# A change to a kernel

A Trainium2 kernel in raw Bass. Each change is traced through the code before it is run; then its result is given, and at the end why.

## The inputs

From the reference program:

~~~python
D_MODEL = 1024
BATCH = 1
SEQ = 256
DEPTH = 2
D_FF = 2816
RWKV_HEADS = 8
RWKV_HEAD_DIM = 64
RWKV_WIDTH = RWKV_HEADS * RWKV_HEAD_DIM
RWKV_DECAY_RANK = 32
RWKV_A_RANK = 32
RWKV_GATE_RANK = 96
MLSTM_HEADS = 4
MLSTM_HEAD_DIM = 128
MLSTM_WIDTH = MLSTM_HEADS * MLSTM_HEAD_DIM
MLSTM_CONV = 4
MLSTM_CHUNK = 128
RWKV_COLS = 3 * RWKV_WIDTH + RWKV_DECAY_RANK + RWKV_A_RANK + RWKV_GATE_RANK
MLSTM_COLS = 4 * MLSTM_WIDTH + 2 * MLSTM_HEADS
GATE_COLS = 2 * D_MODEL
N_IN = RWKV_COLS + MLSTM_COLS + GATE_COLS
RMS_EPS = 1e-6
RWKV_GN_EPS = 64e-5
MLSTM_NORM_EPS = 1e-5
L2_EPS = 1e-12
kernel_name = 'hybrid_rwkv7_mlstm_macaron_adaln'
~~~

The reference program's inputs, by name, type and shape:

~~~text
x: float32 [1, 256, 1024]
c: float32 [1, 1024]
ada_w: float32 [2, 1024, 9216]
ada_b: float32 [2, 9216]
norm_g: float32 [2, 3, 1024]
ffn_w_in: float32 [2, 2, 1024, 5632]
ffn_w_out: float32 [2, 2, 2816, 1024]
mix_w_in: float32 [2, 1024, 5800]
rwkv_mu: float32 [2, 1696]
rwkv_w0: float32 [2, 512]
rwkv_w_up: float32 [2, 32, 512]
rwkv_a0: float32 [2, 512]
rwkv_a_up: float32 [2, 32, 512]
rwkv_g_up: float32 [2, 96, 512]
rwkv_k_k: float32 [2, 512]
rwkv_k_a: float32 [2, 512]
rwkv_r_k: float32 [2, 8, 64]
rwkv_ln_g: float32 [2, 512]
rwkv_ln_b: float32 [2, 512]
mlstm_conv_w: float32 [2, 4, 1024]
mlstm_conv_b: float32 [2, 1024]
mlstm_gate_b: float32 [2, 8]
mlstm_ln_g: float32 [2, 512]
branch_w_rwkv: float32 [2, 512, 1024]
branch_w_mlstm: float32 [2, 512, 1024]
mix_w_out: float32 [2, 1024, 1024]
final_g: float32 [1024]
~~~

## The kernel

This version passes the check below. Parts that the changes do not touch are left out, as marked.

~~~python
from contextlib import ExitStack
import numpy as np
import concourse.bass as bass
from concourse import mybir
F32 = mybir.dt.float32
ALU = mybir.AluOpType
ACT = mybir.ActivationFunctionType
AXX = mybir.AxisListType.X
P = 128
D = 1024
KT = D // P
T = 256
# ... lines 13 to 15 left out
NC = FF // P
SLOTS = 4
SLOT = 3 * D
# ... lines 19 to 45 left out
U_GATES = NC + N_PROJ
U_BRANCH = U_GATES + KT
U_OUT = U_BRANCH + 4
N_MIX = N_PROJ + KT + 4 + 4
# ... lines 50 to 53 left out
    slots, last, held, had = [], [-SLOTS + s for s in range(SLOTS)], [], []
# ... lines 55 to 61 left out
        last[slot] = u
# ... lines 63 to 69 left out
def gate_steps(place):
    first = 0
    for name, n in GATE_PLACES:
        if name == place:
            return range(first, first + n)
        first += n
# ... lines 76 to 88 left out
SEVEN_BEFORE = {}
# ... lines 90 to 108 left out
class Steps:
# ... lines 110 to 116 left out
    def step(self, label=None, layer=None):
        self.count += 1
        if label is not None:
            key = (self.layer if layer is None else layer, label)
            assert key not in self.labels, key
            self.labels[key] = self.count
        return self.sem, 1
    def close(self):
        self.numbers[self.name] = self.labels
    def at(self, l, label):
        if self.known is None:
            return self.sem, 1
        return self.sem, self.known[(l, label)]
    def last(self, l=None):
        return self.sem, self.count
def trunk(nc, numbers, x_in, c_in, ada_w, ada_b, norm_g, ffn_w_in, ffn_w_out, mix_w_in, rwkv_mu, rwkv_w0,
          rwkv_w_up, rwkv_a0, rwkv_a_up, rwkv_g_up, rwkv_k_k, rwkv_k_a, rwkv_r_k, rwkv_ln_g, rwkv_ln_b,
          conv_w, conv_b, gate_b, mlstm_ln_g, branch_r, branch_m, w_out, final_g, out):
    with ExitStack() as ctx:
# ... lines 136 to 139 left out
        def view(flat, *shape):
            names = "abcd"[:len(shape)]
            return flat.rearrange("p (" + " ".join(names) + ") -> p " + " ".join(names),
                                  **dict(zip(names, shape)))
        x = sb("x", [P, KT, T])
        xn = sb("xn", [P, TT, D])
        hT = sb("hT", [P, KT, T])
        ring = sb("ring", [P, SLOTS, SLOT])
# ... lines 148 to 153 left out
        gate_c = sb("gate_c", [P, KT])
        shift_c = sb("shift_c", [P, KT])
        scale_c = sb("scale_c", [P, KT])
        cond = sb("cond", [P, KT])
        final_c = sb("final_c", [P, KT])
# ... lines 159 to 190 left out
        arena = sb("arena", [P, 16128])
        taken = [0]
        def carve(*shape):
            size = int(np.prod(shape))
            flat = arena[:, taken[0]:taken[0] + size]
# ... lines 196 to 201 left out
        parts = carve(8, P)
# ... lines 203 to 214 left out
        layer_sets = [[group_set(set_0), group_set(ring[:, held, :])] for held in HELD]
# ... lines 216 to 229 left out
        m_t = carve(8, 4, 64)
        m_n = carve(3, 8, 64)
        p2, p2t, xt = (carve(8, 64) for n in range(3))
        uz = carve(8, P)
        qt = carve(4, P)
        gt_s = carve(4, 64)
        s_s = carve(4, 64)
# ... lines 237 to 242 stand in the diff
        y_tmp = layer_sets[0][0][2]
        branch_gates = view(ada_stage[:, :, :, :].rearrange("p a b c -> p (a b c)"), KT, 2, T)
        merged = view(xn[:, :, :].rearrange("p a b -> p (a b)"), KT, T)
        yn_r = xn[:, :, 0:512]
        yn_m = xn[:, :, 512:1024]
        ps = ctx.enter_context(nc.psum_tensor("ps", [P, 8, 512], F32))
        def quad(b):
            return view(ps[:, b, :], 4, P)
        def duo(b):
            return view(ps[:, b, :], 2, T)
        slot_full = [sem(f"slot_full{s}") for s in range(SLOTS)]
        slot_free = sem("slot_free")
# ... lines 255 to 270 left out
        PE = Steps("pe_done", numbers, sem("pe_done"))
        DV = Steps("dve_done", numbers, sem("dve_done"))
        AC = Steps("act_done", numbers, sem("act_done"))
        PO = Steps("pool_done", numbers, sem("pool_done"))
        def slot_of(l, use):
            return RING[l * USES + use][0]
        def t_sums_done(l, name):
            return 4 * (1 + [(None, "start"), (0, "mixer"), (0, "half 1"), (1, "mixer")].index((l, name)))
        def landed(l, use):
            u = l * USES + use
            return slot_full[RING[u][0]], 16 * sum(FILL[n % USES] for n in range(u + 1) if RING[n][0] == RING[u][0])
        def freed(l, use):
            return slot_free, RING[l * USES + use][1] + 1
# ... lines 284 to 293 left out
        def _(sp):
            def chunk(l, half, c):
                use = half * (NC + N_MIX) + c
                slot, col = slot_of(l, use), c * P
                if l or use >= SLOTS:
                    sp.wait_ge(*freed(l, use))
                win = ffn_w_in[l:l + 1, half, :, :].rearrange("a (k p) (g n) -> p (a k) g n", p=P, g=2)
                for g in range(2):
                    sp.dma_start(view(ring[:, slot, 0:2048], 8, 2, P)[:, :, g, :], win[:, :, g, col:col + P])\
                      .then_inc(slot_full[slot], 16)
                sp.dma_start(view(ring[:, slot, 2048:3072], 1, D),
# ... lines 305 to 314 left out
            for l in range(DEPTH):
# ... lines 316 to 318 left out
                for b, pieces in enumerate(PROJ):
                    use = NC + b
                    sp.wait_ge(*freed(l, use))
                    dst = view(ring[:, slot_of(l, use), 0:8 * WIDE[b]], 8, WIDE[b])
                    for col, width, at in pieces:
                        sp.dma_start(dst[:, :, at:at + width], win[:, :, col:col + width])\
                          .then_inc(slot_full[slot_of(l, use)], 16)
                for ct in range(KT):
                    use = U_GATES + ct
                    slot = slot_of(l, use)
                    sp.wait_ge(*freed(l, use))
                    for n, col in enumerate((C_GR, C_GM)):
                        sp.dma_start(view(ring[:, slot, n * 1024:n * 1024 + 1024], 8, P),
                                     win[:, :, col + ct * P:col + ct * P + P]).then_inc(slot_full[slot], 16)
                for n in range(4):
                    use = U_BRANCH + n
                    slot, cols = slot_of(l, use), slice(n % 2 * 512, n % 2 * 512 + 512)
                    sp.wait_ge(*freed(l, use))
                    if use == HELD_TO:
                        sp.wait_ge(*DV.at(l, "qt 1"))
                    sp.dma_start(view(ring[:, slot, 0:2048], 4, 512),
                                 (branch_m, branch_r)[n // 2][ll, :, cols].rearrange("a (k p) n -> p (a k) n", p=P))\
                      .then_inc(slot_full[slot], 16)
                for n in range(4):
                    use = U_OUT + n
                    slot = slot_of(l, use)
                    sp.wait_ge(*freed(l, use))
                    sp.dma_start(view(ring[:, slot, 0:2048], 8, 256),
# ... lines 347 to 356 left out
        def _(po):
# ... lines 358 to 372 left out
            for n, value in enumerate((RMS_EPS, GN_EPS, ML_EPS, float(np.log(2.0 ** 8)))):
# ... lines 374 to 418 left out
            for l in range(DEPTH):
                for half in range(2):
                    for n, (layer, col) in enumerate(ada_blocks(l, half)):
                        for h in range(UNITS):
                            u = (ADA_BEFORE[l, half] + n) * UNITS + h
                            po.wait_ge(ada_done, 4 * units_summed(u - 2))
                            if half and n == 0:
                                po.wait_ge(*DV.at(l, "merge 3"))
# ... lines 427 to 429 left out
        def _(ac):
            def act(out_, in_, func, label=None, **kw):
                nc.scalar.activation(out_, in_, func, **kw).then_inc(*AC.step(label))
# ... lines 433 to 450 left out
            def ffn(l, half, before):
                nc.scalar.preload_act_table(ACT.Silu)
                for c in range(NC):
# ... lines 454 to 467 left out
                    if seven(l, half, c):
                        ac.wait_ge(bank_ready, SEVEN_BEFORE[l, half, c] + 1)
                        nc.scalar.activation(parts[:, 7, :], ps[:, base(c), 0:P], ACT.Copy).then_inc(first_copied, 1)
# ... lines 471 to 478 left out
            def params_of(l, first=0, end=N_PARAM_DMAS):
# ... lines 480 to 505 left out
                for dst, src in params[first:end]:
                    ac.dma_start(dst, src).then_inc(params_full, 16)
            for t in range(TT):
                for n in range(2):
                    ac.wait_ge(*PE.at(None, f"x turned {t} {n}"))
                    act(x[:, 4 * n:4 * n + 4, t * P:t * P + P], quad(2 * t + n), ACT.Copy, f"x {t} {n}")
# ... lines 512 to 517 left out
            for n in range(2):
                ac.wait_ge(*PE.at(None, f"row {n}"))
                act(xn[0:1, n, 0:BLOCK], ps[0:1, n, :], ACT.Copy, f"row {n}")
            ac.wait_ge(*DV.at(None, "factors start"))
            modulated(None, "start")
            for l in range(DEPTH):
# ... lines 524 to 529 left out
                def raw_tiles(first, bank, label):
                    ac.wait_ge(*PE.at(l, label))
                    act(raw[:, first:first + 2, 1:T + 1], duo(bank), ACT.Copy, label)
                def conv_tiles(first, bank, label):
                    ac.wait_ge(*PE.at(l, label))
                    act(conv_in[:, first:first + 2, 3:T + 3], duo(bank), ACT.Copy, label)
                def gates(place):
                    for s in gate_steps(place):
                        if s % 16 == 15:
                            ct = s // 16
                            ac.wait_ge(*PE.at(l, f"gates {ct}"))
                            act(branch_gates[:, ct], duo(GATE_BANK[ct]), ACT.Sigmoid, f"gates {ct}")
                def sigmoids(g):
                    ac.wait_ge(*PE.at(l, f"up {g}"))
                    for n, (dst, rows) in enumerate(((sw, RB_W0), (aa, RB_A0))):
                        for q in range(2):
                            p = 2 * g + q
                            act(dst[:, q, :], duo(6 + n)[:, q, :], ACT.Sigmoid, f"sigmoids {g}" if n and q else None,
# ... lines 548 to 568 left out
                act(raw_g[:, 1:T + 1], ps[0:96, 1, 256:512], ACT.Copy, "low rank")
# ... lines 570 to 574 left out
                act(R[:, li, :], ps[0:4, 5, 0:256], ACT.Copy)
                act(R[:, fp, :], ps[0:4, 4, 0:256], ACT.Copy, "i f")
# ... lines 577 to 607 left out
                act(sig_o[:, 0:2, :], duo(0), ACT.Sigmoid, "o 0")
                ac.wait_ge(*PE.at(l, "k turned"))
                for h in range(NH):
                    act(wk[:, h, :], quad(6)[:, h, :], ACT.Copy, "wk" if h == 3 else None,
                        scale=cols_m[:, 16 + h:17 + h])
                for b in range(2):
                    ac.wait_ge(*PE.at(l, f"state {b}"))
                    act(c_aug[:, 2 * b:2 * b + 2, :], duo(4 + b)[:, :, 0:129], ACT.Copy, f"state {b}")
                ac.wait_ge(*PE.at(l, "o 1"))
                act(sig_o[:, 2:4, :], duo(1), ACT.Sigmoid, "o 1")
# ... lines 618 to 621 left out
                for g in range(2):
# ... lines 623 to 625 left out
                    for name, dst, bank in (("v", v_tm, 0), ("a", az, 2), ("b", b_tm, 1), ("k", k_tm, 3)):
                        ac.wait_ge(*PE.at(l, f"turned {name} {g}"))
                        if name == "a":
                            act(az[:, :, 0:64], view(ps[:, bank, :], 8, 64), ACT.Copy, f"turned a {g}")
                        else:
                            act(dst[:, :, :, :], view(ps[:, bank, :], 2, 2, P), ACT.Copy, f"turned {name} {g}")
                    gates(f"masks {g} b")
                    def copy(label, dst, bank):
                        for n in range(2):
                            four = slice(4 * n, 4 * n + 4)
                            ac.wait_ge(*PE.at(l, f"{label} {g} {n}"))
                            act(dst[:, four, :], view(ps[:, 3 * n + bank, 0:256], 4, 64), ACT.Copy, f"{label} {g} {n}")
# ... lines 638 to 642 left out
                    act(az[:, :, 64:128], view(ps[:, 1, :], 8, 64), ACT.Copy, f"z0 {g}")
# ... lines 644 to 652 left out
                    for n in range(2):
                        ac.wait_ge(*PE.at(l, f"uz {g} {n}"))
                        act(uz[:, 4 * n:4 * n + 4, :], quad(3 * n), ACT.Copy, f"uz {g} {n}")
                    ac.wait_ge(*PE.at(l, f"h {g}"))
                    h_c = h_s.rearrange("p (q c) n -> p c q n", q=2)
                    act(h_c[:, 0::2], view(ps[:, 4, 0:256], 2, 2, 64), ACT.Copy)
                    act(h_c[:, 1], view(ps[:, 5, 0:128], 2, 64), ACT.Copy, f"h {g}")
                    gates(f"y {g} a")
                    gates(f"y {g} b")
                    gates(f"y {g} c")
# ... lines 663 to 668 stand in the diff
                if l + 1 == DEPTH:
                    ac.dma_start(rows_c[:, :], final_g.rearrange("(k p) -> k p", p=P)).then_inc(g_full, 16)
                ffn(l, 1, (l, "mixer"))
                if l + 1 < DEPTH:
                    scaled_ahead(l, "half 1")
                    root(l, "half 1")
                    modulated(l, "half 1")
# ... lines 676 to 688 left out
        def _(dv):
            V = nc.vector
            def link(l, ins, label=None):
                ins.then_inc(*DV.step(label))
                dv.wait_ge(*DV.last(l))
            def free(ins, label=None):
                ins.then_inc(*DV.step(label))
# ... lines 696 to 716 left out
            def factors(l, name, gate, shift, factor, gain_rows):
                if gate is not None:
                    free(V.tensor_scalar(gate_c[:, :], mod[:, gate:gate + 8], factor, factor, ALU.mult, ALU.add),
                         f"gate {name}")
                if shift is not None:
# ... lines 722 to 726 left out
            def modulated(l, name):
# ... lines 728 to 730 left out
                for b in range(1, 4):
                    two, k = slice(2 * b, 2 * b + 2), 2 * b + 1
                    free(V.tensor_tensor(hT[:, two, :], x[:, two, :],
                                         rs[:, :].unsqueeze(1).broadcast_to([P, 2, T]), ALU.mult),
# ... lines 735 to 742 left out
                    free(V.tensor_tensor(hT[:, two, :], x[:, two, :], x[:, two, :], ALU.mult))
                dv.wait_ge(*DV.last())
                for b in range(1, 4):
                    if b > 1:
                        dv.wait_ge(*AC.at(l, f"squares {name} {b}"))
                    link(l, V.tensor_tensor(hT[:, 0:2, :], hT[:, 0:2, :], hT[:, 2 * b:2 * b + 2, :], ALU.add),
                         f"squares {name}" if b == 3 else None)
# ... lines 750 to 759 stand in the diff
                for b in range(4):
                    residual_part(l, name, b)
            def ffn(l, half, before):
                for c in range(NC):
                    n = (2 * l + half) * NC + c
                    if c == 0 and before[1] != "start":
                        dv.wait_ge(gu_ready, n + 1)
# ... lines 767 to 775 left out
                    if seven(l, half, c):
                        dv.wait_ge(gu_ready, n + 1)
                        both = view(ps[:, base(c):base(c) + 2, :].rearrange("p a b -> p (a b)"), 8, P)
                        dv.wait_ge(first_copied, SEVEN_BEFORE[l, half, c] + 1)
                        link(l, V.tensor_tensor(parts[:, 0:2, :], parts[:, 7:8, :].broadcast_to([P, 2, P]),
                                                both[:, 1:5:3, :], ALU.add))
                        link(l, V.tensor_tensor(parts[:, 2:4, :], parts[:, 1:2, :].broadcast_to([P, 2, P]),
                                                both[:, 2:6:3, :], ALU.add))
                        V.tensor_tensor(parts[:, 4:7:2, :], parts[:, 2:4, :], both[:, 3:7:3, :], ALU.add)\
                         .then_inc(parts_ready, 1)
                        free(V.tensor_tensor(parts[:, 5, :], parts[:, 2, :], both[:, 5, :], ALU.add))
# ... lines 787 to 790 left out
                    if c >= 2:
                        dv.wait_ge(slot_free, l * USES + half * (NC + N_MIX) + c - 1)
                    up = parts[:, 4:6, :].rearrange("p a b -> p (a b)") if seven(l, half, c) else \
# ... lines 794 to 800 left out
                    if c == NC - 2:
                        dv.wait_ge(*PE.at(l, f"ada {half}"))
                        if half == 0:
# ... lines 804 to 806 left out
                            first = 32 if l else 16
                            link(l, V.tensor_tensor(mod[:, first:64], ps[:, 7, 0:64 - first],
                                                    par_a[:, R_ADA + first:R_ADA + 64], ALU.add))
                            factors(l, "half 0", 16, 24, 0.5, R_NORM + 8)
                        else:
# ... lines 812 to 814 left out
                            if l + 1 == DEPTH:
                                dv.wait_ge(*PE.at(l, "final column"))
                                link(l, V.tensor_copy(final_c[:, :], ps[:, 6, 128:136]))
                                free(V.tensor_tensor(final_diag, ident[:, :].unsqueeze(1).broadcast_to([P, KT, P]),
                                                     final_c[:, :].unsqueeze(2).broadcast_to([P, KT, P]),
# ... lines 820 to 824 left out
            def token_sums(l, name):
                dv.wait_ge(*PO.at(None, "constants"))
                x11, x12, x21, x22 = (hT[:, k:k + 4, t:t + P] for k in (0, 4) for t in (0, P))
                t1, t2, t3, t4 = (t_sums[:, n] for n in range(4))
# ... lines 829 to 832 left out
                V.tensor_tensor(t1, x12, x11, ALU.subtract).then_inc(t_summed, 1)
                V.tensor_tensor(t3, x22, x12, ALU.subtract).then_inc(t_summed, 1)
                dv.wait_ge(t_summed, done - 3)
                V.tensor_tensor(t2, x22, t1, ALU.subtract).then_inc(t_summed, 1)
                dv.wait_ge(t_summed, done - 1)
                V.tensor_tensor(t4, x21, t2, ALU.subtract).then_inc(t_summed, 1)
            def weight_sums(l, half, c):
                if c >= NC or not seven(l, half, c):
                    return
                use, done = half * (NC + N_MIX) + c, 4 * SEVEN_BEFORE[l, half, c]
                w = view(ring[:, slot_of(l, use), 0:2048], 8, 2, P)
                a11, a12, a21, a22 = (w[:, k:k + 4, g, :] for g in range(2) for k in (0, 4))
                s1, s2, s3, s4 = (w_sums[:, c % 2, n] for n in range(4))
                dv.wait_ge(*landed(l, use))
                V.tensor_tensor(s1, a21, a22, ALU.add).then_inc(w_summed, 1)
                V.tensor_tensor(s3, a11, a21, ALU.subtract).then_inc(w_summed, 1)
                dv.wait_ge(w_summed, done + 1)
                V.tensor_tensor(s2, s1, a11, ALU.subtract).then_inc(w_summed, 1)
                dv.wait_ge(w_summed, done + 3)
                V.tensor_tensor(s4, a12, s2, ALU.subtract).then_inc(w_summed, 1)
            def params(l, label, bank):
                dv.wait_ge(*PE.at(l, label))
                free(V.tensor_copy(par_a[:, 0:ROWS_A], ps[:, bank, 128:128 + ROWS_A]))
                link(l, V.tensor_copy(par_b[:, 0:ROWS_B], ps[:, bank, 256:256 + ROWS_B]), label)
# ... lines 857 to 863 left out
            def head_sums(l, y4, groups, size, sqv, name):
# ... lines 865 to 869 left out
                link(l, V.tensor_tensor(y4, y4, per_head(mean, groups, size), ALU.subtract))
# ... lines 871 to 879 left out
            def per_head(a, groups, size):
                return view(a, 2, groups // 2).unsqueeze(3).broadcast_to([P, 2, groups // 2, size])
# ... lines 882 to 893 left out
            for b in range(1, 4):
                two = slice(2 * b, 2 * b + 2)
                free(V.tensor_tensor(hT[:, two, :], x[:, two, :], rs[:, :].unsqueeze(1).broadcast_to([P, 2, T]),
# ... lines 897 to 902 left out
            for l in range(DEPTH):
                DV.layer = l
                ffn(l, 0, (l - 1, "half 1") if l else (None, "start"))
                residual(l, "half 0")
# ... lines 907 to 910 left out
                for i, bank in ((0, 4), (1, 7)):
                    ahead(l, "half 0", i, bank, raw[:, i, 1:T + 1])
# ... lines 913 to 919 left out
                def shift(cur, prev, mu, dst, label, scratch):
                    link(l, V.tensor_tensor(scratch, prev, cur, ALU.subtract))
# ... lines 922 to 944 left out
                def prep_first(g):
# ... lines 946 to 948 left out
                    if g:
                        dv.wait_ge(slot_free, HELD_BEFORE[l] + 1)
# ... lines 951 to 992 left out
                def convolved(first, label):
                    dv.wait_ge(*AC.at(l, label))
                    for i in (first, first + 1):
# ... lines 996 to 1026 left out
                for c in range(2):
                    for h in range(NH):
                        free(V.scalar_tensor_tensor(
                            e_t[:, 4 * c + h, :], duo(6 + h // 2)[:, h % 2, c * P:c * P + P],
# ... lines 1031 to 1055 left out
                for c in range(2):
                    free(V.tensor_tensor(ym4[:, c], num[:, 4 * c:4 * c + 4, 0:128],
                                         stat[:, 2, 4 * c:4 * c + 4].unsqueeze(2).broadcast_to([P, 4, P]),
# ... lines 1059 to 1062 left out
                for h in range(NH):
# ... lines 1064 to 1066 left out
                    free(V.scalar_tensor_tensor(y_m[:, h, :], duo(4 + h // 2)[:, h % 2, :],
# ... lines 1068 to 1070 left out
                for g in range(2):
# ... lines 1072 to 1076 left out
                    for q in range(2):
                        dv.wait_ge(*PE.at(l, f"m_t {g} {q}"))
                        for h in range(2):
                            free(V.tensor_tensor(m_t[:, 4 * q + h:4 * q + h + 3:2], view(ps[:, 2 * h + q, :], 2, 4, 64),
                                                 mask_t[:, :, :].unsqueeze(1).broadcast_to([P, 2, 4, 64]), ALU.mult),
                                 f"m_t {g} {2 * h + q}")
                    dv.wait_ge(*PE.at(l, f"m_n {g}"))
                    for m in range(3):
                        free(V.tensor_tensor(m_n[:, m].rearrange("p (e h) n -> p h e n", h=2),
                                             ps[:, 4:6, 0:256].rearrange("p h (e n) -> p h e n", n=64),
                                             mask_n[:, m, :].unsqueeze(1).unsqueeze(1).broadcast_to([P, 2, 4, 64]),
                                             ALU.mult), f"m_n {g} {m}")
                        if m == 0:
                            dv.wait_ge(*DV.at(l, f"m_t {g} 3"))
                            free(V.tensor_tensor(xt[:, :, :], m_t[:, :, 0, :],
                                                 ident2[:, :].unsqueeze(1).broadcast_to([P, 8, 64]), ALU.add),
                                 f"xt 1 {g}")
                    def half(n, bank):
                        return view(ps[:, 3 * n + bank, 0:256], 4, 64)
                    def evac(label, n, dst, bank):
                        dv.wait_ge(*PE.at(l, f"{label} {g} {n}"))
                        free(V.tensor_copy(dst[:, 4 * n:4 * n + 4, :], half(n, bank)), f"{label} {g} {n}")
# ... lines 1099 to 1121 left out
                    free(V.tensor_tensor(view(diag.rearrange("p a b -> p (a b)"), 2, 2, 64),
                                         ident2[:, :].unsqueeze(1).unsqueeze(1).broadcast_to([P, 2, 2, 64]),
                                         view(pend[:, g, :], 2, 4)[:, :, 1:3].unsqueeze(3).broadcast_to([P, 2, 2, 64]),
# ... lines 1125 to 1135 left out
                    h3, s2 = h_s.rearrange("p (q c) n -> p q c n", q=2), s_s.rearrange("p (q c) n -> p q c n", q=2)
                    for c in (1, 2):
                        dv.wait_ge(*PE.at(l, f"chain {g} {c}"))
                        free(V.tensor_tensor(s2[:, :, c - 1, :], view(ps[:, 3, 128 * (c - 1):128 * c], 2, 64),
# ... lines 1140 to 1144 left out
                head_sums(l, y_heads[1], 8, 64, head_sq, "r 1")
                head_scaled(l, y_heads[1], 8, 64, "r 1")
                for p in range(4):
                    scratch = y_tmp[:, p % 2, :]
                    dv.wait_ge(*PE.at(l, f"y turned {p // 2}"))
                    link(l, V.tensor_scalar(scratch, duo(2 * (p // 2))[:, p % 2, :], par_b[:, RB_LNG + p:RB_LNG + p + 1],
                                            par_b[:, RB_LNB + p:RB_LNB + p + 1], ALU.mult, ALU.add))
                    link(l, V.tensor_tensor(scratch, scratch, y_r[:, p, :], ALU.add))
# ... lines 1153 to 1171 stand in the diff
                if l + 1 < DEPTH:
                    residual(l, "half 1")
                    squares(l, "half 1")
                    modulated(l, "half 1")
            dv.wait_ge(*DV.at(DEPTH - 1, "gate half 1"))
            for b in range(4):
                residual_part(DEPTH - 1, "half 1", b)
# ... lines 1179 to 1192 left out
        def _(pe):
            def mm(out_, lhsT, rhs, start=True, stop=True, **kw):
                return nc.tensor.matmul(out_, lhsT, rhs, start=start, stop=stop, **kw)
            def turn(out_, in_):
                n = in_.shape[0]
                return nc.tensor.transpose(out_, in_, ident[0:n, 0:n])
            def first_squares():
                for k in range(KT):
                    if k % 2 == 0:
                        pe.wait_ge(*AC.at(None, f"squares start {k // 2}"))
                    last = mm(ps[:, 6, 0:T], ones[:, 0:P], hT[:, k, :], start=(k == 0), stop=(k == KT - 1))
                last.then_inc(*PE.step("sum start"))
            def ahead(l, name, w0, w1):
                pe.wait_ge(*DV.at(l, f"factors {name}"))
                for n, w in enumerate((w0, w1)):
                    for k in range(KT):
                        if n == 0:
                            pe.wait_ge(*AC.at(l, f"scaled {name} {k}"))
                        if n and k == KT // 2:
# ... lines 1212 to 1215 left out
                        last = mm(ps[:, (4, 7)[n], 0:T + 1], w(k), scaled[:, k, :], start=(k == 0),
                                  stop=(k == KT - 1))
                        if n == k == 0:
                            last.then_inc(slot_free, 1)
# ... lines 1220 to 1222 left out
            def ada_columns(bank, at, first, blocks, label):
                red = ada_red[:, first:first + blocks, :].rearrange("p a (b c) -> p (a b) c", c=4)
                for b in range(4):
                    last = mm(ps[32 * b:32 * b + 32, bank, at:at + 4 * blocks], spread[:, :], red[:, :, b])
                last.then_inc(*PE.step(label))
            def params(label, bank):
                turn(ps[:, bank, 128:128 + ROWS_A], rows_a[0:ROWS_A, :])
                turn(ps[:, bank, 256:256 + ROWS_B], rows_b[0:ROWS_B, :]).then_inc(*PE.step(label))
            def ffn(l, half, name, before):
                use0 = half * (NC + N_MIX)
                n0 = (2 * l + half) * NC
                def up(c):
                    w = view(ring[:, slot_of(l, use0 + c), 0:2048], 8, 2, P)
                    pe.wait_ge(*landed(l, use0 + c))
# ... lines 1237 to 1244 left out
                    for g in range(2):
                        for k in range(KT):
                            if c == (before[1] != "start") and g == 0:
                                hT_ready(*before, k)
                            last = mm(duo(base(c))[:, g, :], w[:, k, g, :], hT[:, k, :], start=(k == 0),
                                      stop=(k == KT - 1))
                    last.then_inc(gu_ready, 1)
                def up_of_seven(c, w):
                    x11, x12, x21, x22 = (lambda j, k=k, t=t: hT[:, k + j, t:t + P] for k in (0, 4) for t in (0, P))
                    a11, a12, a21, a22 = (lambda j, k=k, g=g: w[:, k + j, g, :] for g in range(2) for k in (0, 4))
                    t1, t2, t3, t4 = (lambda j, n=n: t_sums[:, n, j, :] for n in range(4))
                    s1, s2, s3, s4 = (lambda j, n=n: w_sums[:, c % 2, n, j, :] for n in range(4))
                    summed = 4 * SEVEN_BEFORE[l, half, c]
                    both = view(ps[:, base(c):base(c) + 2, :].rearrange("p a b -> p (a b)"), 8, P)
                    def product(place, a, b):
                        for j in range(4):
                            last = mm(both[:, place, :], a(j), b(j), start=(j == 0), stop=(j == 3))
                        return last
                    product(0, a11, x11)
                    product(1, a12, x21)
                    pe.wait_ge(t_summed, t_sums_done(*before))
                    product(3, a22, t4)
                    pe.wait_ge(w_summed, summed + 2)
                    product(2, s3, t3).then_inc(bank_ready, 1)
# ... lines 1269 to 1271 left out
                    product(4, s2, t2)
                    product(5, s1, t1)
                    pe.wait_ge(w_summed, summed + 4)
                    product(6, s4, x22).then_inc(gu_ready, 1)
# ... lines 1276 to 1286 left out
                def down(c):
                    w = view(ring[:, slot_of(l, use0 + c), 2048:3072], 8, P)
                    pe.wait_ge(hid_ready, n0 + c + 1)
                    for k in range(KT):
                        last = mm(duo(k // 2)[:, k % 2, :], w[:, k, :], hid[:, c % 2, :],
                                  start=(c == 0 and k % 2 == 0), stop=(c == NC - 1), skip_group_check=True)
                        if c == NC - 1 and k % 2:
                            last.then_inc(*PE.step(f"Y {name} {k // 2}"))
                    if c < NC - 1:
                        last.then_inc(slot_free, 1)
# ... lines 1297 to 1308 left out
            for t in range(TT):
                for k in range(KT):
# ... lines 1311 to 1314 left out
            def ada_row(n):
                for k in range(KT):
                    if k % 4 == 0:
                        pe.wait_ge(first_full[4 * n + k // 4], 16)
                    last = mm(ps[0:1, n, :], cond[:, k:k + 1], ada_first[:, 4 * n + k // 4, k % 4, :],
                              start=(k == 0), stop=(k == KT - 1))
# ... lines 1321 to 1338 left out
            for l in range(DEPTH):
# ... lines 1340 to 1342 left out
                owed = [False]
                def block_of(b):
                    use = NC + b
                    pe.wait_ge(*landed(l, use))
                    return view(ring[:, slot_of(l, use), 0:8 * WIDE[b]], 8, WIDE[b])
                def product(out_, w, cols, tokens=None, after=False):
                    for k in range(KT):
# ... lines 1350 to 1355 left out
                        if k == 0 and owed[0]:
                            last.then_inc(slot_free, 1)
# ... lines 1358 to 1363 left out
                def gates(place):
                    for s in gate_steps(place):
                        ct, half, k = s // 16, s // 8 % 2, s % 8
                        use = U_GATES + ct
                        if s % 16 == 0:
                            pe.wait_ge(*landed(l, use))
# ... lines 1370 to 1374 left out
                        if owed[0]:
                            last.then_inc(slot_free, 1)
# ... lines 1377 to 1526 left out
                for g in range(2):
# ... lines 1528 to 1532 left out
                    def turned(name, bank, source):
                        pe.wait_ge(*DV.at(l, f"m_t {g} {bank}"))
# ... lines 1535 to 1544 left out
                    for q in range(2):
                        for t in range(TT):
                            for n, src in enumerate((bt, kt)):
# ... lines 1548 to 1568 left out
                    def batch(label, n, bank, lhsT, rhs, waits, wide=64):
                        for w in waits:
                            pe.wait_ge(*w)
                        for i in range(4 * n, 4 * n + 4):
                            at = i % 4 * wide
                            for c in chunks:
                                dst = ps[c, 3 * n + bank, at:at + wide]
                                last = mm(dst, lhsT[c, i, :], ident2[c, :] if rhs is None else rhs[c, i, :])
# ... lines 1577 to 1579 left out
                    for n in range(2):
                        first = [DV.at(l, f"m_n {g} 0"), AC.at(l, f"turned {'ak'[n]} {g}")]
                        batch("p2", n, 0, nt, n16, first + ([DV.at(l, f"m_n {g} 2")] if n else []))
# ... lines 1583 to 1617 left out
                    def chunks_of(t, first, end):
                        for c in range(max(2 * t, first), min(2 * t + 2, end)):
# ... lines 1620 to 1669 left out
                for b in range(2):
                    for p in (2 * b, 2 * b + 1):
                        last = mm(duo(1 + 2 * b)[:, p % 2, :], up_g[:, p * P:p * P + P], low_g[:, :])
                    last.then_inc(*PE.step(f"g {b}"))
                gates("tail")
                def y_turned(b):
                    pe.wait_ge(*DV.at(l, f"r {b} normed"))
                    for p in (2 * b, 2 * b + 1):
                        for t in range(TT):
                            last = turn(duo(2 * b)[:, p % 2, t * P:t * P + P], yn_r[:, t, p * P:p * P + P])
                    last.then_inc(*PE.step(f"y turned {b}"))
                def branch(n, j, y, label):
                    use = U_BRANCH + 2 * n + j // 2
                    if j % 2 == 0:
                        pe.wait_ge(*landed(l, use))
                    w = view(ring[:, slot_of(l, use), 0:2048], 4, 512)
                    for i in range(2):
                        at = (2 * j + i) % 4 * P
                        for k in range(4):
                            last = mm(duo(4 + j)[:, i, :], w[:, k, at:at + P], y[:, k, :], start=(k == 0),
                                      stop=(k == 3))
                            if i == k == 0 and owed[0]:
                                last.then_inc(slot_free, 1)
                                owed[0] = False
                    last.then_inc(*PE.step(f"{label} {j}"))
                    owed[0] = j % 2 == 1
                pe.wait_ge(*DV.at(l, "y 1"))
                y_turned(0)
                for j in range(4):
                    if j >= 2:
                        pe.wait_ge(*AC.at(l, f"gates {4 + j}"))
                    branch(0, j, y_m, "branch m")
                    if j == 1:
                        y_turned(1)
                pe.wait_ge(*DV.at(l, "y_r"))
# ... lines 1705 to 1726 stand in the diff
            for b in range(4):
                pe.wait_ge(*DV.at(DEPTH - 1, f"x half 1 {b}"))
                if b == 3:
                    pe.wait_ge(*DV.at(DEPTH - 1, "end squares"))
                    for n in range(2):
                        for t in range(TT):
                            last = mm(ps[:, 0, t:t + 1], hT[:, n, t * P:t * P + P], ones[:, 0:1],
# ... lines 1734 to 1758 left out
~~~

## The check

Each version is built for the chip and then run in the instruction-level simulator with its race detector on. The run must end, and the outputs must be finite and agree with the reference within bounds. A version can fail by a data race, a semaphore race, a deadlock, NaN or inf, wrong values, a read of memory that it has not written, or a refusal by the build. The simulator fills memory that was never written with NaN and refuses most reads of bytes that still belong to an earlier tile. The race detector takes semaphore waits and drains, with what follows from them, as order. Queue order serves between TensorE's matmuls and transposes, except in the row-tile case below; on another engine it does not order a compute instruction's write after an earlier compute instruction's read, whatever the distance. It also counts as data races, when nothing orders them, two engines on one PSUM bank and 32-partition quadrant, reads included; two matmuls from different row tiles of one tiling mode into one bank and quadrant; and two Pool instructions in which different Q7 cores both read or both write the same 16 partitions, the cores being counted from each operand's start partition. A wait on an engine's compute instruction covers its earlier compute instructions. Most reads of SBUF or PSUM bytes last written under another tensor's name are refused, padding included.

## Change 1, to the kernel above

~~~diff
--- before.py
+++ after.py
@@ -237,6 +237,8 @@
         h_s = carve(6, 64)
         diag = carve(4, 64)
         ada_first = view(arena[:, 2048:2048 + 6 * 4 * BLOCK], 6, 4, BLOCK)
+        out_sums = view(arena[:, 6144:6144 + 3 * 2048], 3, 4, 4, P)
+        merged_sums = view(arena[:, 1024:3072], 4, 4, P)
         final_diag = view(arena[:, 8192:8192 + D], KT, P)
         scaled = view(arena[:, 13312:13312 + KT * (T + 1)], KT, T + 1)
         shift_tmp = view(xn[:, 0, 0:512], 2, T)
@@ -663,6 +665,11 @@
                 ac.wait_ge(*DV.at(l, "r 1 variance"))
                 act(stat[:, 1, 0:8], stat[:, 1, 0:8], ACT.Sqrt, "r 1 deviation", scale=1.0 / 64, bias=eps[:, 1:2])
                 gates("tail")
+                for p in range(3):
+                    ac.wait_ge(*PE.at(l, f"out bank {p}"))
+                    if p:
+                        ac.wait_ge(*DV.at(l, f"out parts {p - 1}"))
+                    act(parts[:, 7, :], ps[:, 2 * p, 0:P], ACT.Copy, f"out first {p}")
                 scaled_ahead(l, "mixer")
                 root(l, "mixer")
                 modulated(l, "mixer")
@@ -750,10 +757,11 @@
             def ahead(l, name, n, bank, dst, label=None):
                 free(V.tensor_copy(ahead_c[:, n:n + 1], ps[:, bank, T:T + 1]))
                 free(V.tensor_tensor(dst, ps[:, bank, 0:T], rs[:, :], ALU.mult), label)
-            def residual_part(l, name, b):
+            def residual_part(l, name, b, bank=None):
+                bank = b if bank is None else bank
                 dv.wait_ge(*PE.at(l, f"Y {name} {b}"))
                 for k in (2 * b, 2 * b + 1):
-                    free(V.scalar_tensor_tensor(x[:, k, :], duo(b)[:, k % 2, :], gate_c[:, k:k + 1], x[:, k, :],
+                    free(V.scalar_tensor_tensor(x[:, k, :], duo(bank)[:, k % 2, :], gate_c[:, k:k + 1], x[:, k, :],
                                                 ALU.mult, ALU.add), f"x {name} {b}" if k % 2 else None)
             def residual(l, name):
                 dv.wait_ge(*DV.at(l, f"gate {name}"))
@@ -1153,19 +1161,57 @@
                     dv.wait_ge(*PE.at(l, f"g {p // 2}"))
                     free(V.tensor_tensor(y_r[:, p, :], scratch, duo(1 + 2 * (p // 2))[:, p % 2, :], ALU.mult),
                          "y_r" if p == 3 else None)
+                m11, m12, m21, m22 = (merged[:, k:k + 4, t:t + P] for k in (0, 4) for t in (0, P))
+                t1, t2, t3, t4 = (merged_sums[:, n] for n in range(4))
+                def out_weight_sums(p):
+                    use = U_OUT + p
+                    w = view(ring[:, slot_of(l, use), 0:2048], 8, 2, P)
+                    a11, a12, a21, a22 = (w[:, k:k + 4, g, :] for g in range(2) for k in (0, 4))
+                    s1, s2, s3, s4 = (out_sums[:, p, n] for n in range(4))
+                    dv.wait_ge(*landed(l, use))
+                    free(V.tensor_tensor(s1, a21, a22, ALU.add), f"out s1 {p}")
+                    free(V.tensor_tensor(s3, a11, a21, ALU.subtract), f"out s3 {p}")
+                    dv.wait_ge(*DV.at(l, f"out s1 {p}"))
+                    link(l, V.tensor_tensor(s2, s1, a11, ALU.subtract), f"out s2 {p}")
+                    free(V.tensor_tensor(s4, a12, s2, ALU.subtract), f"out s4 {p}")
                 for j in range(4):
                     part = branch_gates[:, 2 * j:2 * j + 2, 1, :]
                     dv.wait_ge(*AC.at(l, f"gates {2 * j + 1}"))
                     dv.wait_ge(*PE.at(l, f"branch m {j}"))
                     free(V.tensor_tensor(part, part, duo(4 + j), ALU.mult), f"branch m {j}")
+                out_weight_sums(0)
                 for j in range(4):
                     two = slice(2 * j, 2 * j + 2)
                     part = branch_gates[:, two, 0, :]
                     dv.wait_ge(*PE.at(l, f"branch r {j}"))
                     link(l, V.tensor_tensor(part, part, duo(4 + j), ALU.mult))
                     link(l, V.tensor_tensor(merged[:, two, :], part, branch_gates[:, two, 1, :], ALU.add), f"merge {j}")
+                    if j == 1:
+                        free(V.tensor_tensor(t1, m12, m11, ALU.subtract), "out t1")
+                        out_weight_sums(1)
+                dv.wait_ge(*DV.last(l))
+                free(V.tensor_tensor(t3, m22, m12, ALU.subtract), "out t3")
+                link(l, V.tensor_tensor(t2, m22, t1, ALU.subtract), "out t2")
+                free(V.tensor_tensor(t4, m21, t2, ALU.subtract), "out t4")
                 factors(l, "mixer", 40, 48, 1.0, R_NORM + 16)
-                residual(l, "mixer")
+                out_weight_sums(2)
+                for p in range(3):
+                    both = view(ps[:, 2 * p:2 * p + 2, :].rearrange("p a b -> p (a b)"), 8, P)
+                    dv.wait_ge(*PE.at(l, f"out {p}"))
+                    dv.wait_ge(*AC.at(l, f"out first {p}"))
+                    if p:
+                        dv.wait_ge(*DV.at(l, f"x mixer {p - 1}"))
+                    link(l, V.tensor_tensor(parts[:, 0:2, :], parts[:, 7:8, :].broadcast_to([P, 2, P]),
+                                            both[:, 1:5:3, :], ALU.add), f"out parts {p}")
+                    link(l, V.tensor_tensor(parts[:, 2:4, :], parts[:, 1:2, :].broadcast_to([P, 2, P]),
+                                            both[:, 2:6:3, :], ALU.add))
+                    free(V.tensor_tensor(parts[:, 4:7:2, :], parts[:, 2:4, :], both[:, 3:7:3, :], ALU.add))
+                    link(l, V.tensor_tensor(parts[:, 5, :], parts[:, 2, :], both[:, 5, :], ALU.add))
+                    for i, halves in enumerate((parts[:, 0:7:6, :], parts[:, 4:6, :])):
+                        new = view(x[:, 2 * p + i, :], 2, P)
+                        free(V.scalar_tensor_tensor(new, halves, gate_c[:, 2 * p + i:2 * p + i + 1], new,
+                                                    ALU.mult, ALU.add), f"x mixer {p}" if i else None)
+                residual_part(l, "mixer", 3, bank=6)
                 squares(l, "mixer")
                 modulated(l, "mixer")
                 ffn(l, 1, (l, "mixer"))
@@ -1705,22 +1751,61 @@
                 for j in range(4):
                     pe.wait_ge(*DV.at(l, f"branch m {j}"))
                     branch(1, j, y_r, "branch r")
-                for d in range(KT):
-                    use = U_OUT + d // 2
-                    if d % 2 == 0:
-                        pe.wait_ge(*landed(l, use))
-                    w = view(ring[:, slot_of(l, use), 0:2048], 8, 256)
-                    for k in range(KT):
-                        if d == 0:
-                            pe.wait_ge(*DV.at(l, f"merge {k // 2}"))
-                        last = mm(duo(d // 2)[:, d % 2, :], w[:, k, (d % 2) * P:(d % 2) * P + P], merged[:, k, :],
-                                  start=(k == 0), stop=(k == KT - 1))
+                def out_pair(p):
+                    w = view(ring[:, slot_of(l, U_OUT + p), 0:2048], 8, 2, P)
+                    both = view(ps[:, 2 * p:2 * p + 2, :].rearrange("p a b -> p (a b)"), 8, P)
+                    a11, a12, a21, a22 = (w[:, k:k + 4, g, :] for g in range(2) for k in (0, 4))
+                    return both, a11, a12, a22, *(out_sums[:, p, n] for n in range(4))
+                def seventh(out_, a, b, label=None):
+                    for k in range(4):
+                        last = mm(out_, a[:, k, :], b[:, k, :], start=(k == 0), stop=(k == 3))
                         if k == 0 and owed[0]:
                             last.then_inc(slot_free, 1)
                             owed[0] = False
-                    if d % 2:
-                        last.then_inc(*PE.step(f"Y mixer {d // 2}"))
-                        owed[0] = True
+                    if label is not None:
+                        last.then_inc(*PE.step(label))
+                m11, m12, m21, m22 = (merged[:, k:k + 4, t:t + P] for k in (0, 4) for t in (0, P))
+                t1, t2, t3, t4 = (merged_sums[:, n] for n in range(4))
+                pe.wait_ge(*DV.at(l, "merge 1"))
+                for p in range(3):
+                    both, a11, a12, a22, s1, s2, s3, s4 = out_pair(p)
+                    pe.wait_ge(*landed(l, U_OUT + p))
+                    seventh(both[:, 0, :], a11, m11)
+                pe.wait_ge(*DV.at(l, "out t1"))
+                for p in range(2):
+                    both, a11, a12, a22, s1, s2, s3, s4 = out_pair(p)
+                    pe.wait_ge(*DV.at(l, f"out s1 {p}"))
+                    seventh(both[:, 5, :], s1, t1)
+                pe.wait_ge(*DV.at(l, "merge 3"))
+                for p in range(3):
+                    both, a11, a12, a22, s1, s2, s3, s4 = out_pair(p)
+                    seventh(both[:, 1, :], a12, m21)
+                    pe.wait_ge(*DV.at(l, "out t3"))
+                    pe.wait_ge(*DV.at(l, f"out s3 {p}"))
+                    seventh(both[:, 2, :], s3, t3)
+                    pe.wait_ge(*DV.at(l, "out t4"))
+                    seventh(both[:, 3, :], a22, t4, f"out bank {p}")
+                    if p == 2:
+                        pe.wait_ge(*DV.at(l, "out s1 2"))
+                        seventh(both[:, 5, :], s1, t1)
+                    pe.wait_ge(*DV.at(l, "out t2"))
+                    pe.wait_ge(*DV.at(l, f"out s2 {p}"))
+                    seventh(both[:, 4, :], s2, t2)
+                    pe.wait_ge(*DV.at(l, f"out s4 {p}"))
+                    seventh(both[:, 6, :], s4, m22, f"out {p}")
+                    owed[0] = True
+                w = view(ring[:, slot_of(l, U_OUT + 3), 0:2048], 8, 256)
+                pe.wait_ge(*landed(l, U_OUT + 3))
+                for i in range(2):
+                    for k in range(KT):
+                        last = mm(duo(6)[:, i, :], w[:, k, i * P:i * P + P], merged[:, k, :], start=(k == 0),
+                                  stop=(k == KT - 1))
+                        if k == 0 and owed[0]:
+                            last.then_inc(slot_free, 1)
+                            owed[0] = False
+                last.then_inc(*PE.step("Y mixer 3"))
+                owed[0] = True
+                pe.wait_ge(*DV.at(l, "x mixer 2"))
                 ffn(l, 1, "half 1", (l, "mixer"))
             PE.layer = "end"
             pe.wait_ge(*DV.at(DEPTH - 1, "final diagonals"))
~~~

### Trace

1. Hunks in order.
 - Views: `out_sums` on arena 6144:12288 as [3,4,4,128], and `merged_sums` on arena 1024:3072 as [4,4,128].
 - ACT: for p = 0..2, a copy of bank 2p, columns 0:128, into `parts[:, 7]`.
 - DVE helper: `residual_part` takes a bank.
 - DVE mixer: weight sums, token sums, three seven-product evacuations, then part 3 from bank 6.
 - PE: the eight full out projections become three seven-product pairs on banks 2p and 2p+1, a plain pair on bank 6, and a wait on `x mixer 2`.

2. Algebra. The generators give a11=(k0,g0), a12=(k4,g0), a21=(k0,g1), a22=(k4,g1). Tokens give m11=(k0,t0), m12=(k0,t1), m21=(k4,t0), m22=(k4,t1). The sums are t1=m12-m11, t3=m22-m12, t2=m22-t1, t4=m21-t2, and s1=a21+a22, s3=a11-a21, s2=s1-a11, s4=a12-s2. `parts[0]` = P0+P1 = C11 and `parts[1]` = P0+P4. `parts[2]` adds P2 and `parts[3]` adds P5. `parts[4]` = parts2+P3 = C21, `parts[6]` = parts3+P6 = C12, and `parts[5]` = parts2+P5 = C22. The residual takes `parts[:, 0:7:6]` (C11, C12) for block 2p and `parts[:, 4:6]` (C21, C22) for 2p+1. The (8,2,P) view of the slot's first 2048 words is the old (8,256) one. The values are right.

3. PSUM before the first product. Banks 0 to 3 held `y turned` (0, 2) and `g` (1, 3). DVE reads them up to `y_r`, and PE waits `DV y_r` before branch r. Does p=2, place 0, in bank 4 meet the DVE read of `duo(4)`? PE waits `merge 1`, and merge 0 was linked before it. Bank 5 is first written after `merge 3`, by place 5 of p=2, since place 5 of p=0 and p=1 lies in banks 1 and 3. Bank 6 also comes after `merge 3`.

4. Accumulation bits. Each `seventh` runs its four k matmuls without another group between, and start clears bits, not data (the Trainium skill, PSUM page). Place 5, done early, keeps its data when places 4 and 6 start. No open group is cut.

5. ACT against PE on bank 2p. `out bank p` is attached to place 3, the last write in bank 2p. Places 4, 5 and 6 lie in bank 2p+1. ACT reads bank 2p only, so there is no collision. DVE reads places 1..6 after `PE out p` and `AC out first p`, so ACT and DVE never share the bank. While DVE reads banks 0, 1, PE may write 2 to 6, and ACT may read bank 2 after `out bank 1`, all disjoint from banks 0, 1.

6. Parts reuse. For p=1 ACT waits `DV out parts 0`, the reader of `parts[:, 7]`. DVE for p=1 waits `x mixer 0`, the second residual instruction, which covers the first. Inside p, the two links order parts 0:4, and the link on `parts[5]` also covers the free 4/6 write before the residual reads. All of these close.

7. Sums on DVE. In `out_weight_sums`, s2 waits for s1, s4 follows a link on s2. t1 comes after the link of merge 1. `dv.wait_ge(*DV.last(l))` covers t1 before t2, and t4 follows the link on t2. Does the residual read `gate_c` unordered now that `residual` is gone? `out_weight_sums(2)` waits on `out s1 2`, issued after the gate instruction, so the gate is covered.

8. PE reads of sums. s1, t1, s3, t3, t4, t2, s2, s4 each have a wait on their own label. m11 needs merged[0:4], given by `merge 1`; m21 and m22 come after `merge 3`. For p=2, place 5 waits `out s1 2`. The plain pair reads all of merged after `merge 3`.

9. Ring and deadlock. With four distinct slots after the held one returns, U_OUT+0, +1, +2 need U_BRANCH+0, +1, +2 freed, at the starts of branch m 2, branch r 0 and branch r 2. DVE waits for landed(U_OUT+0) after branch m 3, for +1 after merge 1, and PE wants all three after merge 1. PE has issued branch r 3 by then, so +2 can land. U_OUT+3 needs U_BRANCH+3, freed by the first `seventh`, which is p=0 place 0 and, after `merge 1`, needs only `landed(U_OUT)`. No cycle.

10. Count of `slot_free`: one at the first seventh, one each at p=1 and p=2 place 1, one at the plain pair, and one owed on leaving. The old code gave d=0, 2, 4, 6 and one owed, the same total. Is DVE finished with a slot when it is freed? The free after `out p` follows the wait on `out s4 p`, DVE's last read of that slot, and it covers s1 to s3.

11. Cross-engine progress. DVE at p=0 waits `out 0` and `out first 0`. PE for p=2 needs `out s1 2`, which DVE issues before the evacuation loop. ACT's p=1 needs `out parts 0`. ACT's `scaled_ahead` follows `out first 2`, and DVE does not need it until later. PE's last wait, `x mixer 2`, needs `out 2` and `out first 2` only. It progresses.

12. After the mixer. `ahead` writes banks 4 and 7: bank 4 is protected by the new `x mixer 2` wait, bank 7 by `merge 3`. Bank 6 is read by the last residual; a squares sum placed there would follow linked DVE squares, though those PE lines are left out. `scaled` begins at 13312, above 12288. `final_diag` at 8192 is written near the end of the last ffn, after `Y mixer 3`.

13. Arena neighbours. `out_sums[0]` is written after branch m 3, while PE still has to read `y_r`; t1 and `out_sums[1]` are written while branch r 2 and 3 may run. The placement of `y_r`, `y_m`, `parts`, `t_sums` and `y_tmp` is in left-out lines. DVE's waits on `AC gates 7` and `PE branch m 3` cover earlier ACT and PE users of those words. The last `y_r` instruction reads `y_tmp[:, 1]` and is not waited for before `out_weight_sums(0)`; this matters only if that scratch lies in 6144:8192. By t1, PE's branch r wait on `y_r` covers it. m_t through diag total 7808 words of 16128, so m_t starts at 8320 or lower. Nothing printed shows an overlap with a live array.

14. Operand legality: each DVE instruction has at most one PSUM tensor input, fp32, with all starts at partition 0. ACT reads PSUM and writes SBUF. New labels are unique per layer. `Y mixer 0..2` vanish, and the only printed waiter is `residual_part`, now called for b=3.

15. Weighing: the printed order is complete in every place traced. The riskiest new access is the early write of `out_sums` and `merged_sums` into the arena while `y_r` is still read; old readers are closed by `dv.wait_ge(*AC.at(l, f"gates {2 * j + 1}"))` and `dv.wait_ge(*PE.at(l, f"branch m {j}"))`, and only unseen placement remains open. The forecast is a pass, with a data race as the alternative.

Verdict before the run: it passes the check (chance of passing: 77 in 100).

### Result

The version passed the check. It also gave the right result on a Trainium2 chip.

## Why change 1 passed

A near version failed with a data race:

~~~text
RaceCondition: Single-core race (core 0)
WRITE(arena) without proper synchronization with prior op READ(arena) which is DVE instruction #653, but this WRITE is only synchronized with DVE instructions through #652.
[cut]
~~~

From that version to this one:

~~~diff
--- before.py
+++ after.py
@@ -1200,4 +1200,6 @@
                     dv.wait_ge(*PE.at(l, f"out {p}"))
                     dv.wait_ge(*AC.at(l, f"out first {p}"))
+                    if p:
+                        dv.wait_ge(*DV.at(l, f"x mixer {p - 1}"))
                     link(l, V.tensor_tensor(parts[:, 0:2, :], parts[:, 7:8, :].broadcast_to([P, 2, P]),
                                             both[:, 1:5:3, :], ALU.add), f"out parts {p}")
~~~

The easiest place to break is reuse of `parts` between pairs. At the end of pair p, two `free` residual instructions read `parts[:, 0:7:6, :]` and `parts[:, 4:6, :]`. The next pair then writes `parts[:, 0:2, :]`, which shares entry 0 with the first read.

The link on `parts[:, 5, :]` precedes both reads. ACT's wait on `out parts {p - 1}` names a still earlier instruction, and `out {p}` comes from PE, whose last DVE wait before it is on a weight sum issued before the loop. Only `dv.wait_ge(*DV.at(l, f"x mixer {p - 1}"))` orders the reads before the write. Its label sits on the second residual, so it covers the first.

The near version lacks just that wait. Its message reports a `WRITE(arena)` after a DVE `READ(arena)` #653, synchronized only through #652. Likely #652 is the linked write of `parts[:, 5, :]` and #653 the first residual; the message does not name the lines.

The deciding rule comes from the stated check and the message: on DVE, queue order does not order a write after an earlier read. The near version on a chip: not run.

The trace in hindsight. The forecast was right. Step 6 decided it: "for p=1 ACT waits `DV out parts 0`", and inside DVE the wait on `x mixer 0` "covers the first". That is the reuse which the near version left open. Step 15 ranked the early `out_sums` and `merged_sums` writes as riskier; the near version shows the `parts` reuse failing once one wait is gone.

The 7808 words, the start at 8320 or lower and the `slot_free` total of four plus one owed recount correctly.

Step 9 assumed the slot mapping and step 13 the arena placement, both in left-out lines. The pass settles for the checker that neither gives a race or deadlock, `y_tmp` against `out_weight_sums(0)` included; the chip run shows only a right result.

To carry over. When a loop on VectorE reuses scratch that unlinked instructions of the previous trip still read, find a wait or an explicit drain that covers the last reader before the first overwrite. A wait on another engine helps only as far as the DVE instruction that the engine's own waits, with what follows from them, cover.
